# A change to a kernel

A Trainium2 kernel in Tile for eight cores. Each change is traced through the code before it is run; then its result is given, and at the end why.

## The inputs

From the reference program:

~~~python
D_MODEL = 2048
BATCH = 1
SEQ = 256
DEPTH = 1
N_MIXERS = 3
N_HEADS = 16
HEAD_DIM = D_MODEL // N_HEADS
D_FF = 4 * D_MODEL
CONV_WIDTH = 31
MOBA_BLOCK = 256
MOBA_TOPK = 3
MOBA_Q_CHUNK = 16
FOX_Q_BLOCK = 128
NORM_EPS = 1e-6
NEG_INF = -1e30
LAYER_MIXERS = tuple(i % N_MIXERS for i in range(DEPTH))
N_CONV = LAYER_MIXERS.count(0)
N_MOBA = LAYER_MIXERS.count(1)
N_FOX = LAYER_MIXERS.count(2)
kernel_name = 'hybrid_conv_moba_fox_decoder'
_drawn_inputs = setup_float32
def setup_float32(seed: int = 0) -> dict:
    key = jax.random.key(0)
    ks = iter(jax.random.split(key, 32))
    d = D_MODEL
    sd = d ** -0.5
    return {
        'x': _normal(next(ks), (BATCH, SEQ, d), 1.0),
        'c': _normal(next(ks), (BATCH, d), 1.0),
        'norm1_g': 1.0 + _normal(next(ks), (DEPTH, d), 0.02),
        'norm2_g': 1.0 + _normal(next(ks), (DEPTH, d), 0.02),
        'mod_w': _normal(next(ks), (DEPTH, d, 6 * d), 0.5 * sd),
        'mod_b': _normal(next(ks), (DEPTH, 6 * d), 0.02),
        'mlp_w1': _normal(next(ks), (DEPTH, d, D_FF), sd),
        'mlp_w2': _normal(next(ks), (DEPTH, D_FF, d), D_FF ** -0.5),
        'conv_w_in': _normal(next(ks), (N_CONV, d, 2 * d), sd),
        'conv_b_in': _normal(next(ks), (N_CONV, 2 * d), 0.02),
        'conv_dw_w': _normal(next(ks), (N_CONV, CONV_WIDTH, d), CONV_WIDTH ** -0.5),
        'conv_dw_b': _normal(next(ks), (N_CONV, d), 0.02),
        'conv_ln_g': 1.0 + _normal(next(ks), (N_CONV, d), 0.02),
        'conv_ln_b': _normal(next(ks), (N_CONV, d), 0.02),
        'conv_w_out': _normal(next(ks), (N_CONV, d, d), sd),
        'conv_b_out': _normal(next(ks), (N_CONV, d), 0.02),
        'moba_w_qkv': _normal(next(ks), (N_MOBA, d, 3 * d), sd),
        'moba_q_g': 1.0 + _normal(next(ks), (N_MOBA, HEAD_DIM), 0.02),
        'moba_k_g': 1.0 + _normal(next(ks), (N_MOBA, HEAD_DIM), 0.02),
        'moba_w_o': _normal(next(ks), (N_MOBA, d, d), sd),
        'fox_w_in': _normal(next(ks), (N_FOX, d, 4 * d + N_HEADS), sd),
        'fox_b_f': 2.0 + _normal(next(ks), (N_FOX, N_HEADS), 0.5),
        'fox_q_g': 1.0 + _normal(next(ks), (N_FOX, HEAD_DIM), 0.02),
        'fox_k_g': 1.0 + _normal(next(ks), (N_FOX, HEAD_DIM), 0.02),
        'fox_w_o': _normal(next(ks), (N_FOX, d, d), sd),
    }
def setup_float32(seed=0):
    import zlib
    import numpy as np
    out = dict(_drawn_inputs(seed))
    spreads = {}
    factors = {'norm1_g': 4.607,
     'norm2_g': 3.335,
     'conv_b_in': 4.783,
     'conv_ln_g': 4.246,
     'conv_ln_b': 4.767,
     'conv_b_out': 2.942,
     'conv_dw_b': 7.004}
    for name, (base, spread) in spreads.items():
        noise = np.random.default_rng([zlib.crc32(name.encode()), seed]).standard_normal(out[name].shape)
        drawn = base * np.exp(spread * noise) if base else spread * noise
        out[name] = jnp.asarray(drawn.astype(out[name].dtype))
    for name, factor in factors.items():
        out[name] = (out[name] * factor).astype(out[name].dtype)
    return out
def setup_inputs():
    return {k: jnp.asarray(v).astype(jnp.bfloat16) for k, v in setup_float32(0).items()}
~~~

## The kernel

This version passes the check below.

~~~python
from concourse import mybir
import concourse.bass as bass
from concourse.masks import make_identity
BF = mybir.dt.bfloat16
F32 = mybir.dt.float32
AF = mybir.ActivationFunctionType
OP = mybir.AluOpType
AX = mybir.AxisListType
GROUPS = [list(range(8))]
ALL = ("core_a", "core_b", "hbm")
TAPS = 31
EPS = 1e-6
R_DW, R_MODB, R_BIN, R_N1, R_N2, R_DWB, R_LNG, R_LNB, R_BOUT, NROWS = 0, 31, 37, 39, 40, 41, 42, 43, 44, 45
def input_shard_spec():
    return {
        "x": (None, None, ALL),
        "norm1_g": (None, ALL),
        "norm2_g": (None, ALL),
        "conv_dw_w": (None, None, ALL),
        "conv_dw_b": (None, ALL),
        "conv_ln_g": (None, ALL),
        "conv_ln_b": (None, ALL),
        "conv_b_out": (None, ALL),
        "conv_w_out": (None, None, ALL),
        "mlp_w1": (None, None, ALL),
        "mlp_w2": (None, ALL, None),
    }
def sync_dep(tc, frm, to, reason):
    tc.add_manual_dep(
        frm.ins, to.ins.name,
        mybir.DependencyInfo(mybir.DependencyClass.Sync, mybir.DependencyReason.DATA),
        reason=reason,
    )
def kernel(tc, ins, outs):
    ET = mybir.EngineType
    with (
        tc.sbuf_pool(name="wts", bufs=1) as wp,
        tc.sbuf_pool(name="act", bufs=1) as ap,
        tc.sbuf_pool(name="tmp", bufs=2) as tp,
        tc.psum_pool(name="acc", bufs=6) as accp,
        tc.psum_pool(name="misc", bufs=2) as mp,
        tc.manual_schedule(engines={ET.PE, ET.Activation, ET.DVE, ET.Pool, ET.SP}),
    ):
        build(tc, ins, outs[0], wp, ap, tp, accp, mp)
def build(tc, ins, out, wp, ap, tp, accp, mp):
    nc = tc.nc
    V, A, T, P, S = nc.vector, nc.scalar, nc.tensor, nc.gpsimd, nc.sync
    if True:
        def acc(name):
            return accp.tile([128, 512], F32, tag="acc", name=name)
        def misc(name, dt=F32, cols=512):
            return mp.tile([128, cols], dt, tag="misc", name=name)
        def small(name, n=2):
            return ap.tile([128, n], F32, name=name)
        x_own = ap.tile([128, 2, 256], BF, name="x_own")
        c_row = ap.tile([16, 128], BF, name="c_row")
        crow = ap.tile([40, 256], BF, name="crow")
        crow2 = ap.tile([5, 256], BF, name="crow2")
        S.dma_start(out=x_own[:], in_=ins["x"][0].rearrange("(b p) d -> p b d", p=128))
        A.dma_start(out=c_row[:], in_=ins["c"][0].rearrange("(k p) -> k p", p=128))
        pid = S.partition_id()
        dummy = small("dummy", 1)
        V.memset(dummy[:], 0.0)
        A.activation(dummy[:], dummy[:], AF.Silu)
        ident = ap.tile([128, 128], BF, name="ident")
        make_identity(nc, ident[:])
        cpad = ap.tile([128, 16, 32], BF, name="cpad")
        V.memset(cpad[:], 0.0)
        ones_c = ap.tile([128, 1], BF, name="ones_c")
        V.memset(ones_c[:], 1.0 / 2048)
        ones_f = small("ones_f", 1)
        V.memset(ones_f[:], 1.0)
        u_pad = ap.tile([128, 2, 288], BF, name="u_pad")
        V.memset(u_pad[:, :, 0:32], 0.0)
        hs = ap.tile([128, 2, 258], BF, name="hs")
        V.memset(hs[:, :, 257:258], 0.0)
        shpad = ap.tile([128, 16, 32], BF, name="shpad")
        V.memset(shpad[:], 0.0)
        identf = ap.tile([128, 128], F32, name="identf")
        V.tensor_copy(identf[:], ident[:])
        id32 = ap.tile([128, 32], BF, name="id32")
        with nc.allow_low_precision("a 0/1 pattern"):
            V.tensor_reduce(id32[:], ident[:].rearrange("p (j c) -> p c j", j=4), AX.X, OP.add)
        modSC = wp.tile([128, 16, 256], BF, tag="ma", name="modSC")
        modSH = wp.tile([128, 16, 256], BF, tag="mb", name="modSH")
        w_in = wp.tile([128, 16, 2, 256], BF, tag="w16", name="w_in")
        w_out = wp.tile([128, 16, 256], BF, name="w_out")
        modG1 = wp.tile([128, 16, 256], BF, name="modG1")
        w1 = wp.tile([128, 16, 1024], BF, name="w1")
        mw = ins["mod_w"][0].rearrange("(k p) n -> p k n", p=128)
        loads = []
        LIMIT = 3 * 512 * 1024
        def load(dst, src, gate=None):
            d = S.dma_start(out=dst, in_=src)
            n = 2
            for e in dst.shape:
                n *= e
            tot = n
            for dd, m in reversed(loads):
                tot += m
                if tot > LIMIT:
                    sync_dep(tc, d, dd, "throttle")
                    break
            if gate is not None:
                sync_dep(tc, d, gate, "exchange first")
            loads.append((d, n))
            return d
        def load_mod(dst, chunk, gate=None):
            for q in range(2):
                load(dst[:, 8 * q:8 * q + 8, :], mw[:, 8 * q:8 * q + 8, bass.ds(pid * 256 + 2048 * chunk, 256)],
                     gate if q == 0 else None)
        wi = ins["conv_w_in"][0].rearrange("(k p) (h n) -> p k h n", p=128, h=2)
        def load_win(k0, k1, gate=None):
            for h in range(2):
                load(w_in[:, k0:k1, h, :], wi[:, k0:k1, h, bass.ds(pid * 256, 256)], gate)
                gate = None
        wo = ins["conv_w_out"][0].rearrange("(k p) n -> p k n", p=128)
        w1r = ins["mlp_w1"][0].rearrange("(k p) n -> p k n", p=128)
        w1v = w1r.rearrange("p (r i) n -> p i r n", i=2)
        w1t = w1.rearrange("p (r i) n -> p i r n", i=2)
        w2r = ins["mlp_w2"][0].rearrange("(k p) n -> p k n", p=128)
        S.dma_start(out=crow[R_MODB:R_MODB + 6, :],
                    in_=ins["mod_b"][0].rearrange("(j d) -> j d", j=6)[:, bass.ds(pid * 256, 256)])
        S.dma_start(out=crow[R_N1:R_N1 + 1, :], in_=ins["norm1_g"][:, :])
        load_mod(modSC, 1)
        S.dma_start(out=crow[R_DW:R_DW + 31, :], in_=ins["conv_dw_w"][0])
        S.dma_start(out=crow[R_BIN:R_BIN + 2, :],
                    in_=ins["conv_b_in"][0].rearrange("(j d) -> j d", j=2)[:, bass.ds(pid * 256, 256)])
        ex = ap.tile([128, 4096], BF, name="ex")
        xT_all = ex.rearrange("p (r j t) -> p r j t", r=8, j=2)
        v_all = ex.rearrange("p (j r t) -> p j r t", r=8, j=2)
        o_all = ex.rearrange("p (q r t) -> p q r t", r=8, q=2)
        sx_all = ap.tile([128, 8, 2], F32, name="sx_all")
        m_all = ap.tile([128, 8, 2], F32, name="m_all")
        sh_all = ap.tile([128, 8, 2], F32, name="sh_all")
        ln_all = ap.tile([128, 8, 4], F32, name="ln_all")
        h_all = ap.tile([128, 2, 8, 258], BF, name="h_all")
        s2_all = ap.tile([128, 8, 2], F32, name="s2_all")
        recv = ap.tile([128, 2, 8, 256], BF, name="recv")
        with tc.collective(
            replica_groups=GROUPS, sems=18,
            shared_outs=[ex[:], sx_all[:], m_all[:], sh_all[:], ln_all[:], h_all[:], s2_all[:], recv[:]],
        ) as cc:
            sems = list(cc.sems)
            def gather(dst, src, pattern="R p f -> S p R f"):
                sem = sems.pop(0)
                n = cc.remote_dma_broadcast_einops(dst, src, remote_sem=sem, repeat=pattern)
                cc.wait_inc(sem, n, acquire=[dst])
            def mv_part(ps, w, n, lhs, ks):
                for k in ks:
                    g = k % 4
                    T.matmul(ps[32 * g:32 * g + 32, 0:n], lhsT=lhs[:, k, :], rhs=w[:, k, 0:n],
                             start=(k < 4), stop=(k >= 12), tile_position=(0, 32 * g))
            def mv_rows(ps, n, name):
                rows = tp.tile([128, 512], F32, tag="mrows", name="mr_" + name)
                A.copy(rows[:, 0:n], ps[:, 0:n])
                return rows
            def mv_cols(rows, n, name):
                cp = misc("mc_" + name)
                for b in range(n // 128):
                    T.matmul(cp[:, b:b + 1], lhsT=rows[:, 128 * b:128 * b + 128], rhs=ones_f[:], start=True, stop=True)
                return cp
            def modvec(w, name):
                ps = misc("mv_" + name)
                mv_part(ps, w, 256, cpad, range(16))
                return mv_cols(mv_rows(ps, 256, name), 256, name)
            def row_bcast(ps, col0, col):
                T.transpose(ps[:, col0:col0 + 128], col.to_broadcast([128, 128]), identf[:])
            def rstd_cols(dst, mean_sq, name):
                t = small("rt_" + name)
                V.tensor_scalar(t[:], mean_sq, EPS, None, OP.add)
                A.activation(t[:], t[:], AF.Sqrt)
                V.reciprocal(dst, t[:])
            xT = ap.tile([128, 2, 256], BF, name="xT")
            xps = misc("xps", BF, 1024)
            for j in range(2):
                for b in range(2):
                    T.transpose(xps[:, 256 * j + 128 * b:256 * j + 128 * b + 128],
                                x_own[:, b, 128 * j:128 * j + 128], ident[:])
            cps = misc("cps", BF, 1024)
            T.transpose(cps[:, 0:16], c_row[:], ident[0:16, 0:16])
            A.activation(cpad[:, :, 0], cps[:, 0:16], AF.Silu)
            xT_copy = V.tensor_copy(xT[:], xps[:, 0:512].rearrange("p (j t) -> p j t", j=2))
            gather(xT_all[:].rearrange("p r j t -> p r (j t)"), xT[:].rearrange("p j t -> p (j t)"))
            sx = small("sx")
            junk = ap.tile([128, 256], F32, name="junk")
            for b in range(2):
                A.activation(junk[:], x_own[:, b, :], AF.Square, scale=2048 ** -0.5, accum_out=sx[:, b:b + 1])
            gather(sx_all[:], sx[:])
            A.activation(dummy[:], dummy[:], AF.Sqrt)
            load_win(0, 2, xT_copy)
            ccol = ap.tile([128, 2, NROWS], F32, name="ccol")
            def con(row, j=None):
                return ccol[:, :, row] if j is None else ccol[:, j, row:row + 1]
            kps = misc("kps", BF, 1024)
            for j in range(2):
                T.transpose(kps[:, 64 * j:64 * j + 40], crow[:, 128 * j:128 * j + 128], ident[0:40, 0:40])
            V.tensor_copy(ccol[:, :, 0:40], kps[:, 0:128].rearrange("p (j n) -> p j n", j=2)[:, :, 0:40])
            mA = modvec(modSC, "sc1")
            mcol = small("mcol")
            m1 = small("m1")
            V.tensor_scalar(m1[:], con(R_MODB + 1), 1.0, None, OP.add)
            V.tensor_tensor(mcol[:], mA[:, 0:2], m1[:], OP.add)
            m_op = V.tensor_tensor(mcol[:], mcol[:], con(R_N1), OP.mult)
            gather(m_all[:], mcol[:])
            load_win(2, 5, m_op)
            load_win(5, 8)
            load_mod(modSH, 0)
            load_win(8, 12)
            load_win(12, 16)
            for r, n in ((R_N2, "norm2_g"), (R_DWB, "conv_dw_b"),
                         (R_LNG, "conv_ln_g"), (R_LNB, "conv_ln_b"), (R_BOUT, "conv_b_out")):
                S.dma_start(out=crow2[r - 40:r - 39, :], in_=ins[n][:, :])
            diag = ap.tile([128, 2, TAPS, 32], BF, name="diag")
            for j in range(2):
                P.tensor_tensor(diag[:, j], id32[:].unsqueeze(1).to_broadcast([128, TAPS, 32]),
                                ccol[:, j, R_DW:R_DW + TAPS].unsqueeze(2).to_broadcast([128, TAPS, 32]), OP.mult)
            sxt = small("sxt")
            V.tensor_reduce(sxt[:], sx_all[:].rearrange("p r b -> p b r"), AX.X, OP.add)
            r1 = small("r1")
            rstd_cols(r1[:], sxt[:], "x")
            A.activation(dummy[:], dummy[:], AF.Sigmoid)
            rps = misc("rps")
            for b in range(2):
                row_bcast(rps, 128 * b, r1[:, b:b + 1])
            rstd1 = ap.tile([128, 256], F32, name="rstd1")
            V.tensor_copy(rstd1[:], rps[:, 0:256])
            xg = ap.tile([128, 8, 2, 256], BF, name="xg")
            for r in range(8):
                for j in range(2):
                    V.scalar_tensor_tensor(xg[:, r, j, :], xT_all[:, r, j, :], m_all[:, r, j:j + 1], rstd1[:],
                                           OP.mult, OP.mult)
            u_ps = {}
            for j in range(2):
                for h in range(2):
                    u_ps[h, j] = acc(f"u{h}{j}")
            def s1(j, h, k):
                T.matmul(u_ps[h, j][:, 0:256], lhsT=w_in[:, k, h, 128 * j:128 * j + 128],
                         rhs=xg[:, k // 2, k % 2, :], start=(k == 0), stop=(k == 15))
            def s1_k(ks):
                for k in ks:
                    for j in range(2):
                        for h in range(2):
                            s1(j, h, k)
            s1_k(range(8))
            mS = modvec(modSH, "sh1")
            shcol = small("shcol")
            V.tensor_tensor(shcol[:], mS[:, 0:2], con(R_MODB + 0), OP.add)
            gather(sh_all[:], shcol[:])
            V.tensor_copy(shpad[:, :, 0], sh_all[:].rearrange("p r j -> p (r j)"))
            s1_k(range(8, 12))
            kps2 = misc("kps2", BF, 1024)
            for j in range(2):
                T.transpose(kps2[:, 8 * j:8 * j + 5], crow2[:, 128 * j:128 * j + 128], ident[0:5, 0:5])
            V.tensor_copy(ccol[:, :, 40:45], kps2[:, 0:16].rearrange("p (j n) -> p j n", j=2)[:, :, 0:5])
            win_f = w_in[:].rearrange("p k h n -> p k (h n)")
            bps = misc("bps")
            mv_part(bps, win_f, 512, shpad, range(12))
            for k in range(12, 16):
                for h in (1, 0):
                    s1(0, h, k)
            mv_part(bps, win_f, 512, shpad, range(12, 16))
            brow = mv_rows(bps, 512, "b")
            for k in range(12, 16):
                for h in (1, 0):
                    s1(1, h, k)
            bcs = mv_cols(brow, 512, "b")
            bcol = small("bcol", 4)
            V.tensor_tensor(bcol[:].rearrange("p (h j) -> p j h", h=2),
                            bcs[:, 0:4].rearrange("p (h j) -> p j h", h=2), ccol[:, :, R_BIN:R_BIN + 2], OP.add)
            for q in range(2):
                load(w_out[:, 8 * q:8 * q + 8, :], wo[:, 8 * q:8 * q + 8, :])
            load_mod(modG1, 2)
            modB = [wp.tile([128, 16, 256], BF, tag=("ma", "mb")[q], name=f"modB{q}") for q in range(2)]
            sg = [ap.tile([128, 256], F32, name=f"sg{j}") for j in range(2)]
            for j in range(2):
                A.activation(sg[j][:], u_ps[1, j][:, 0:256], AF.Sigmoid, bias=bcol[:, 2 + j:3 + j])
            A.activation(dummy[:], dummy[:], AF.Sqrt)
            pts, cvs = [], []
            for j in range(2):
                glu_op = V.scalar_tensor_tensor(u_pad[:, j, 30:286], u_ps[0, j][:, 0:256], bcol[:, j:j + 1], sg[j][:],
                                                OP.add, OP.mult)
                cps = [acc(f"cp{j}{q}") for q in range(4)]
                for s in range(8):
                    for i in range(4):
                        for g in range(4):
                            k = 4 * s + g
                            if k < TAPS:
                                T.matmul(cps[i][32 * g:32 * g + 32, 0:256], lhsT=diag[32 * i:32 * i + 32, j, k, :],
                                         rhs=u_pad[32 * i:32 * i + 32, j, k:k + 256],
                                         start=(s == 0), stop=(k + 4 >= TAPS), tile_position=(32 * i, 32 * g))
                pt = ap.tile([128, 1024], BF, name=f"pt{j}")
                pts.append((pt, cps))
            load_mod(modB[0], 4, glu_op)
            vf = ap.tile([128, 2, 256], F32, name="vf")
            st_ps = misc("st_ps")
            first = True
            for j in range(2):
                pt, cps = pts[j]
                for i in range(4):
                    (A.copy if i % 2 == 0 else V.tensor_copy)(pt[:, 256 * i:256 * i + 256], cps[i][:, 0:256])
                cv = misc(f"cv{j}")
                for i in range(4):
                    T.matmul(cv[32 * i:32 * i + 32, 0:256], lhsT=id32[:], rhs=pt[:, 256 * i:256 * i + 256],
                             start=True, stop=True, tile_position=(0, 32 * i))
                v16 = tp.tile([128, 256], BF, tag="v16", name="v16")
                q16 = tp.tile([128, 256], BF, tag="q16", name="q16")
                V.tensor_scalar(v16[:], cv[:, 0:256], con(R_DWB, j), None, OP.add)
                q_op = A.activation(q16[:], cv[:, 0:256], AF.Square, bias=con(R_DWB, j))
                A.activation(vf[:, j, :], cv[:, 0:256], AF.Identity, bias=con(R_DWB, j))
                for s, src in enumerate((v16, q16)):
                    for b in range(2):
                        cidx = 4 * j + 2 * s + b
                        T.matmul(st_ps[:, cidx:cidx + 1], lhsT=src[:, 128 * b:128 * b + 128], rhs=ones_c[:],
                                 start=True, stop=True)
            st = small("st", 4)
            V.tensor_copy(st[:], st_ps[:, 0:4])
            V.tensor_tensor(st[:], st[:], st_ps[:, 4:8], OP.add)
            gather(ln_all[:], st[:])
            lt = small("lt", 4)
            V.tensor_reduce(lt[:], ln_all[:].rearrange("p r b -> p b r"), AX.X, OP.add)
            mu2 = small("mu2")
            V.tensor_tensor(mu2[:], lt[:, 0:2], lt[:, 0:2], OP.mult)
            var = small("var")
            V.tensor_tensor(var[:], lt[:, 2:4], mu2[:], OP.subtract)
            V.tensor_scalar(var[:], var[:], 0.0, EPS, OP.max, OP.add)
            sd = small("sd")
            A.activation(sd[:], var[:], AF.Sqrt)
            A.activation(dummy[:], dummy[:], AF.Silu)
            lps = misc("lps")
            for b in range(2):
                row_bcast(lps, 128 * b, lt[:, b:b + 1])
            z = [ap.tile([128, 256], F32, name=f"z{j}") for j in range(2)]
            rl = small("rl")
            V.reciprocal(rl[:], sd[:])
            lps2 = misc("lps2")
            for b in range(2):
                row_bcast(lps2, 128 * b, rl[:, b:b + 1])
            for j in range(2):
                V.tensor_tensor(z[j][:], vf[:, j, :], lps[:, 0:256], OP.subtract)
            vT = ap.tile([128, 2, 256], BF, name="vT")
            for j in range(2):
                V.tensor_tensor(z[j][:], z[j][:], lps2[:, 0:256], OP.mult)
                v_op = A.activation(vT[:, j, :], z[j][:], AF.Silu, bias=con(R_LNB, j), scale=con(R_LNG, j))
                gather(v_all[:, j], vT[:, j, :])
            A.activation(dummy[:], dummy[:], AF.Sqrt)
            load_mod(modB[1], 3, v_op)
            for q in range(2):
                load(w1t[:, 0, 2 * q:2 * q + 2, :], w1v[:, 0, 2 * q:2 * q + 2, :])
            mG1 = modvec(modG1, "g1")
            g1p = small("g1p")
            V.scalar_tensor_tensor(g1p[:], mG1[:, 0:2], 1.0, con(R_MODB + 2), OP.add, OP.add)
            gb = small("gb")
            V.tensor_tensor(gb[:], g1p[:], con(R_BOUT), OP.mult)
            xb = ap.tile([128, 2, 256], F32, name="xb")
            for i in range(2):
                V.tensor_scalar(xb[:, i, :], xT[:, i, :], gb[:, i:i + 1], None, OP.add)
            mB = modvec(modB[0], "sc2")
            sc2 = small("sc2")
            V.tensor_tensor(sc2[:], mB[:, 0:2], con(R_MODB + 4), OP.add)
            gs2 = small("gs2")
            V.scalar_tensor_tensor(gs2[:], sc2[:], 1.0, con(R_N2), OP.add, OP.mult)
            gg = small("gg")
            V.tensor_tensor(gg[:], g1p[:], gs2[:], OP.mult)
            xbg = ap.tile([128, 2, 256], F32, name="xbg")
            for i in range(2):
                V.tensor_scalar(xbg[:, i, :], xb[:, i, :], gs2[:, i:i + 1], None, OP.mult)
            y_ps = [acc(f"y{i}") for i in range(2)]
            def wout_mm(i, j, r):
                T.matmul(y_ps[i][:, 0:256], lhsT=w_out[:, 2 * r + j, 128 * i:128 * i + 128], rhs=v_all[:, j, r, :],
                         start=(j == 0 and r == 0), stop=(j == 1 and r == 7))
            for r in range(8):
                for i in range(2):
                    wout_mm(i, 0, r)
            ps = misc("mv_sh2")
            mv_part(ps, modB[1], 256, cpad, range(16))
            sh2r = mv_rows(ps, 256, "sh2")
            for r in range(8):
                wout_mm(0, 1, r)
            mB = mv_cols(sh2r, 256, "sh2")
            V.tensor_tensor(hs[:, :, 256], mB[:, 0:2], con(R_MODB + 3), OP.add)
            for r in range(8):
                wout_mm(1, 1, r)
            x1T = ap.tile([128, 2, 256], F32, name="x1T")
            s2_ps = misc("s2_ps")
            for i in range(2):
                h_op = V.scalar_tensor_tensor(hs[:, i, 0:256], y_ps[i][:, 0:256], gg[:, i:i + 1], xbg[:, i, :],
                                              OP.mult, OP.add)
                gather(h_all[:, i], hs[:, i, :])
            for i in range(2):
                V.scalar_tensor_tensor(x1T[:, i, :], y_ps[i][:, 0:256], g1p[:, i:i + 1], xb[:, i, :], OP.mult, OP.add)
                sq = tp.tile([128, 256], BF, tag="sq", name="sq")
                A.activation(sq[:], x1T[:, i, :], AF.Square)
                for b in range(2):
                    T.matmul(s2_ps[:, 2 * i + b:2 * i + b + 1], lhsT=sq[:, 128 * b:128 * b + 128], rhs=ones_c[:],
                             start=True, stop=True)
            s2 = small("s2")
            V.tensor_copy(s2[:], s2_ps[:, 0:2])
            V.tensor_tensor(s2[:], s2[:], s2_ps[:, 2:4], OP.add)
            gather(s2_all[:], s2[:])
            gate = h_op
            for i in range(2):
                for q in range(2 * (1 - i), 4):
                    load(w1t[:, i, 2 * q:2 * q + 2, :], w1v[:, i, 2 * q:2 * q + 2, :], gate)
                    gate = None
            w2t = [wp.tile([128, 4, 2048], BF, tag=("w16", "w2b")[q], name=f"w2_{q}") for q in range(2)]
            modG2 = wp.tile([128, 16, 256], BF, tag="ma", name="modG2")
            for f in range(8):
                load(w2t[f // 4][:, f % 4, :], w2r[:, f, :])
            load_mod(modG2, 5)
            x1t = ap.tile([128, 2, 256], F32, name="x1t")
            for b in range(2):
                xp = misc("xp")
                for i in range(2):
                    T.transpose(xp[:, 128 * i:128 * i + 128], x1T[:, i, 128 * b:128 * b + 128], identf[:])
                V.tensor_copy(x1t[:, b, :], xp[:, 0:256])
            u2 = ap.tile([128, 8, 256], BF, name="u2")
            def w1_mm(ps, f, i, r, start, stop):
                T.matmul(ps[:, 0:257], lhsT=w1[:, 2 * r + i, 128 * f:128 * f + 128], rhs=h_all[:, i, r, 0:257],
                         start=start, stop=stop)
            rstd2 = ap.tile([128, 256], F32, name="rstd2")
            def w1_post(ps, f):
                b = tp.tile([128, 1], F32, tag="b1", name="b1")
                z = tp.tile([128, 256], F32, tag="z1", name="z1")
                V.tensor_copy(b[:], ps[:, 256:257])
                V.tensor_tensor(z[:], ps[:, 0:256], rstd2[:], OP.mult)
                V.tensor_scalar(z[:], z[:], b[:], 0.0, OP.add, OP.max)
                A.activation(u2[:, f, :], z[:], AF.Square)
            f_ps = [acc(f"f{f}") for f in range(6)]
            for r in range(8):
                for f in range(6):
                    w1_mm(f_ps[f], f, 0, r, r == 0, False)
            s2t = small("s2t")
            V.tensor_reduce(s2t[:], s2_all[:].rearrange("p r b -> p b r"), AX.X, OP.add)
            r2 = small("r2")
            rstd_cols(r2[:], s2t[:], "2")
            r2ps = misc("r2ps")
            for b in range(2):
                row_bcast(r2ps, 128 * b, r2[:, b:b + 1])
            V.tensor_copy(rstd2[:], r2ps[:, 0:256])
            for f in range(6):
                for r in range(8):
                    w1_mm(f_ps[f], f, 1, r, False, r == 7)
                w1_post(f_ps[f], f)
            for f in range(6, 8):
                ps = acc(f"f{f}")
                for i in range(2):
                    for r in range(8):
                        w1_mm(ps, f, i, r, i == 0 and r == 0, i == 1 and r == 7)
                w1_post(ps, f)
            part = ap.tile([128, 2, 8, 256], BF, name="part")
            w2v = [w[:].rearrange("p k (s c) -> p k s c", s=8) for w in w2t]
            def w2_mm(ps, f, b, s0, ns, c0, nc_):
                T.matmul(ps[:], lhsT=u2[:, f, 128 * b:128 * b + 128],
                         rhs=w2v[f // 4][:, f % 4, s0:s0 + ns, c0:c0 + nc_], start=(f == 0), stop=(f == 7))
            def evac(n, dst, ps):
                (A.copy if n % 2 == 0 else V.tensor_copy)(dst, ps)
            def send_piece(b, c0, n):
                sem = sems.pop(0)
                rv, pt_ = recv[:, b, :, c0:c0 + n], part[:, b, :, c0:c0 + n]
                inc = cc.remote_dma_broadcast_einops(rv, pt_, remote_sem=sem, rearrange="R p S f -> S p R f")
                cc.wait_inc(sem, inc, acquire=[rv])
            def finish_piece(b, c0, n):
                sp = misc("sum")
                for r in range(8):
                    T.matmul(sp[:, 0:n], lhsT=ident[:], rhs=recv[:, b, r, c0:c0 + n], start=(r == 0), stop=(r == 7))
                ft = tp.tile([128, 256], F32, tag="ft", name="ft")
                V.tensor_tensor(ft[:, 0:n], sp[:, 0:n], g2b[:, c0:c0 + n], OP.mult)
                fo = tp.tile([128, 256], BF, tag="fo", name="fo")
                V.tensor_tensor(fo[:, 0:n], ft[:, 0:n], x1t[:, b, c0:c0 + n], OP.add)
                gather(o_all[:, b, :, c0:c0 + n], fo[:, 0:n])
            def store(b):
                S.dma_start(out=out[0, 128 * b:128 * b + 128, :].rearrange("p (r c) -> p r c", r=8), in_=o_all[:, b])
            def half(h):
                for g in range(2):
                    ps = acc(f"o1{h}{g}")
                    for f in range(8):
                        w2_mm(ps, f, 1, 4 * g, 4, 128 * h, 128)
                    evac(g, part[:, 1, 4 * g:4 * g + 4, 128 * h:128 * h + 128],
                         ps[:].rearrange("p (s c) -> p s c", s=4))
                send_piece(1, 128 * h, 128)
            ps0 = [acc(f"o0{g}") for g in range(4)]
            for f in range(8):
                for g in range(4):
                    w2_mm(ps0[g], f, 0, 2 * g, 2, 0, 256)
            for g in range(4):
                evac(g, part[:, 0, 2 * g:2 * g + 2, :].rearrange("p s c -> p (s c)"), ps0[g][:])
            send_piece(0, 0, 256)
            half(0)
            mG2 = modvec(modG2, "g2")
            g2p = small("g2p")
            V.scalar_tensor_tensor(g2p[:], mG2[:, 0:2], 1.0, con(R_MODB + 5), OP.add, OP.add)
            g2ps = misc("g2ps")
            for i in range(2):
                row_bcast(g2ps, 128 * i, g2p[:, i:i + 1])
            g2b = ap.tile([128, 256], F32, name="g2b")
            V.tensor_copy(g2b[:], g2ps[:, 0:256])
            finish_piece(0, 0, 256)
            store(0)
            half(1)
            finish_piece(1, 0, 128)
            finish_piece(1, 128, 128)
            store(1)
~~~

## The check

Each version is built for the chip and then run in the instruction-level simulator with its race detector on. The run must end, and the outputs must be finite and agree with the reference within bounds. A version can fail by a data race, a semaphore race, a deadlock, NaN or inf, wrong values, a read of memory that it has not written, or a refusal by the build. The simulator fills memory that was never written with NaN and refuses most reads of bytes that still belong to an earlier tile. Tile gives a tile its slot at its first write; tiles of one tag take their slots in the order in which the code first writes them, while other ready work may be reordered; a deadlock over slots is found when the kernel is built.

## Change 1, to the kernel above

~~~diff
--- before.py
+++ after.py
@@ -10,7 +10,7 @@
 ALL = ("core_a", "core_b", "hbm")
 TAPS = 31
 EPS = 1e-6
-R_DW, R_MODB, R_BIN, R_N1, R_N2, R_DWB, R_LNG, R_LNB, R_BOUT, NROWS = 0, 31, 37, 39, 40, 41, 42, 43, 44, 45
+R_DW, R_BIN, R_MODB, R_N1, R_N2, R_DWB, R_LNG, R_LNB, R_BOUT, NROWS = 0, 31, 33, 39, 40, 41, 42, 43, 44, 45
 def input_shard_spec():
     return {
         "x": (None, None, ALL),
@@ -54,9 +54,10 @@
             return ap.tile([128, n], F32, name=name)
         x_own = ap.tile([128, 2, 256], BF, name="x_own")
         c_row = ap.tile([16, 128], BF, name="c_row")
-        crow = ap.tile([40, 256], BF, name="crow")
+        crow = ap.tile([33, 256], BF, name="crow")
+        crow1 = ap.tile([7, 256], BF, name="crow1")
         crow2 = ap.tile([5, 256], BF, name="crow2")
-        S.dma_start(out=x_own[:], in_=ins["x"][0].rearrange("(b p) d -> p b d", p=128))
+        A.dma_start(out=x_own[:], in_=ins["x"][0].rearrange("(b p) d -> p b d", p=128))
         A.dma_start(out=c_row[:], in_=ins["c"][0].rearrange("(k p) -> k p", p=128))
         pid = S.partition_id()
         dummy = small("dummy", 1)
@@ -64,6 +65,8 @@
         A.activation(dummy[:], dummy[:], AF.Silu)
         ident = ap.tile([128, 128], BF, name="ident")
         make_identity(nc, ident[:])
+        zero16 = ap.tile([128, 256], BF, name="zero16")
+        V.memset(zero16[:], 0.0)
         cpad = ap.tile([128, 16, 32], BF, name="cpad")
         V.memset(cpad[:], 0.0)
         ones_c = ap.tile([128, 1], BF, name="ones_c")
@@ -71,7 +74,7 @@
         ones_f = small("ones_f", 1)
         V.memset(ones_f[:], 1.0)
         u_pad = ap.tile([128, 2, 288], BF, name="u_pad")
-        V.memset(u_pad[:, :, 0:32], 0.0)
+        V.memset(u_pad[:], 0.0)
         hs = ap.tile([128, 2, 258], BF, name="hs")
         V.memset(hs[:, :, 257:258], 0.0)
         shpad = ap.tile([128, 16, 32], BF, name="shpad")
@@ -81,6 +84,8 @@
         id32 = ap.tile([128, 32], BF, name="id32")
         with nc.allow_low_precision("a 0/1 pattern"):
             V.tensor_reduce(id32[:], ident[:].rearrange("p (j c) -> p c j", j=4), AX.X, OP.add)
+        sel = ap.tile([128, 4, 32], BF, name="sel")
+        V.tensor_copy(sel[:], ident[:].rearrange("p (g c) -> p g c", g=4))
         modSC = wp.tile([128, 16, 256], BF, tag="ma", name="modSC")
         modSH = wp.tile([128, 16, 256], BF, tag="mb", name="modSH")
         w_in = wp.tile([128, 16, 2, 256], BF, tag="w16", name="w_in")
@@ -119,10 +124,11 @@
         w1v = w1r.rearrange("p (r i) n -> p i r n", i=2)
         w1t = w1.rearrange("p (r i) n -> p i r n", i=2)
         w2r = ins["mlp_w2"][0].rearrange("(k p) n -> p k n", p=128)
-        S.dma_start(out=crow[R_MODB:R_MODB + 6, :],
+        load_mod(modSC, 1)
+        S.dma_start(out=crow1[0:6, :],
                     in_=ins["mod_b"][0].rearrange("(j d) -> j d", j=6)[:, bass.ds(pid * 256, 256)])
-        S.dma_start(out=crow[R_N1:R_N1 + 1, :], in_=ins["norm1_g"][:, :])
-        load_mod(modSC, 1)
+        S.dma_start(out=crow1[6:7, :], in_=ins["norm1_g"][:, :])
+        load_win(0, 2)
         S.dma_start(out=crow[R_DW:R_DW + 31, :], in_=ins["conv_dw_w"][0])
         S.dma_start(out=crow[R_BIN:R_BIN + 2, :],
                     in_=ins["conv_b_in"][0].rearrange("(j d) -> j d", j=2)[:, bass.ds(pid * 256, 256)])
@@ -146,6 +152,10 @@
                 sem = sems.pop(0)
                 n = cc.remote_dma_broadcast_einops(dst, src, remote_sem=sem, repeat=pattern)
                 cc.wait_inc(sem, n, acquire=[dst])
+            def warm(n):
+                ps = misc("warm")
+                for _ in range(n):
+                    T.matmul(ps[:, 0:256], lhsT=ident[:], rhs=zero16[:], start=True, stop=True)
             def mv_part(ps, w, n, lhs, ks):
                 for k in ks:
                     g = k % 4
@@ -171,6 +181,11 @@
                 V.tensor_scalar(t[:], mean_sq, EPS, None, OP.add)
                 A.activation(t[:], t[:], AF.Sqrt)
                 V.reciprocal(dst, t[:])
+            sx = small("sx")
+            junk = ap.tile([128, 256], F32, name="junk")
+            for b in range(2):
+                A.activation(junk[:], x_own[:, b, :], AF.Square, scale=2048 ** -0.5, accum_out=sx[:, b:b + 1])
+            gather(sx_all[:], sx[:])
             xT = ap.tile([128, 2, 256], BF, name="xT")
             xps = misc("xps", BF, 1024)
             for j in range(2):
@@ -180,41 +195,44 @@
             cps = misc("cps", BF, 1024)
             T.transpose(cps[:, 0:16], c_row[:], ident[0:16, 0:16])
             A.activation(cpad[:, :, 0], cps[:, 0:16], AF.Silu)
-            xT_copy = V.tensor_copy(xT[:], xps[:, 0:512].rearrange("p (j t) -> p j t", j=2))
+            A.activation(dummy[:], dummy[:], AF.Sqrt)
+            V.tensor_copy(xT[:], xps[:, 0:512].rearrange("p (j t) -> p j t", j=2))
             gather(xT_all[:].rearrange("p r j t -> p r (j t)"), xT[:].rearrange("p j t -> p (j t)"))
-            sx = small("sx")
-            junk = ap.tile([128, 256], F32, name="junk")
-            for b in range(2):
-                A.activation(junk[:], x_own[:, b, :], AF.Square, scale=2048 ** -0.5, accum_out=sx[:, b:b + 1])
-            gather(sx_all[:], sx[:])
-            A.activation(dummy[:], dummy[:], AF.Sqrt)
-            load_win(0, 2, xT_copy)
             ccol = ap.tile([128, 2, NROWS], F32, name="ccol")
             def con(row, j=None):
                 return ccol[:, :, row] if j is None else ccol[:, j, row:row + 1]
-            kps = misc("kps", BF, 1024)
-            for j in range(2):
-                T.transpose(kps[:, 64 * j:64 * j + 40], crow[:, 128 * j:128 * j + 128], ident[0:40, 0:40])
-            V.tensor_copy(ccol[:, :, 0:40], kps[:, 0:128].rearrange("p (j n) -> p j n", j=2)[:, :, 0:40])
-            mA = modvec(modSC, "sc1")
-            mcol = small("mcol")
+            def const_cols(rows, n, r0, name):
+                kps = misc("kps_" + name, BF, 1024)
+                for j in range(2):
+                    T.transpose(kps[:, 64 * j:64 * j + n], rows[:, 128 * j:128 * j + 128], ident[0:n, 0:n])
+                V.tensor_copy(ccol[:, :, r0:r0 + n], kps[:, 0:128].rearrange("p (j n) -> p j n", j=2)[:, :, 0:n])
+            warm(16)
+            ps = misc("mv_sc1")
+            mv_part(ps, modSC, 256, cpad, range(8))
+            const_cols(crow1, 7, R_MODB, "1")
+            mv_part(ps, modSC, 256, cpad, range(8, 16))
             m1 = small("m1")
             V.tensor_scalar(m1[:], con(R_MODB + 1), 1.0, None, OP.add)
+            mA = mv_cols(mv_rows(ps, 256, "sc1"), 256, "sc1")
+            mcol = small("mcol")
             V.tensor_tensor(mcol[:], mA[:, 0:2], m1[:], OP.add)
             m_op = V.tensor_tensor(mcol[:], mcol[:], con(R_N1), OP.mult)
             gather(m_all[:], mcol[:])
             load_win(2, 5, m_op)
             load_win(5, 8)
+            load_win(8, 12)
             load_mod(modSH, 0)
-            load_win(8, 12)
-            load_win(12, 16)
+            load_win(12, 14)
+            load_win(14, 16)
             for r, n in ((R_N2, "norm2_g"), (R_DWB, "conv_dw_b"),
                          (R_LNG, "conv_ln_g"), (R_LNB, "conv_ln_b"), (R_BOUT, "conv_b_out")):
                 S.dma_start(out=crow2[r - 40:r - 39, :], in_=ins[n][:, :])
-            diag = ap.tile([128, 2, TAPS, 32], BF, name="diag")
-            for j in range(2):
-                P.tensor_tensor(diag[:, j], id32[:].unsqueeze(1).to_broadcast([128, TAPS, 32]),
+            diag = ap.tile([128, 2, 32, 32], BF, name="diag")
+            P.memset(diag[:, :, TAPS, :], 0.0)
+            for j in range(2):
+                P.tensor_tensor(diag[:, j, 0:TAPS], id32[:].unsqueeze(1).to_broadcast([128, TAPS, 32]),
                                 ccol[:, j, R_DW:R_DW + TAPS].unsqueeze(2).to_broadcast([128, TAPS, 32]), OP.mult)
+            warm(4)
             sxt = small("sxt")
             V.tensor_reduce(sxt[:], sx_all[:].rearrange("p r b -> p b r"), AX.X, OP.add)
             r1 = small("r1")
@@ -225,6 +243,7 @@
                 row_bcast(rps, 128 * b, r1[:, b:b + 1])
             rstd1 = ap.tile([128, 256], F32, name="rstd1")
             V.tensor_copy(rstd1[:], rps[:, 0:256])
+            warm(8)
             xg = ap.tile([128, 8, 2, 256], BF, name="xg")
             for r in range(8):
                 for j in range(2):
@@ -242,29 +261,32 @@
                     for j in range(2):
                         for h in range(2):
                             s1(j, h, k)
-            s1_k(range(8))
-            mS = modvec(modSH, "sh1")
+            s1_k(range(5))
+            const_cols(crow, 33, R_DW, "0")
+            s1_k(range(5, 10))
+            ps = misc("mv_sh1")
+            mv_part(ps, modSH, 256, cpad, range(16))
+            sh1r = mv_rows(ps, 256, "sh1")
+            s1_k(range(10, 12))
+            mS = mv_cols(sh1r, 256, "sh1")
             shcol = small("shcol")
             V.tensor_tensor(shcol[:], mS[:, 0:2], con(R_MODB + 0), OP.add)
             gather(sh_all[:], shcol[:])
             V.tensor_copy(shpad[:, :, 0], sh_all[:].rearrange("p r j -> p (r j)"))
-            s1_k(range(8, 12))
-            kps2 = misc("kps2", BF, 1024)
-            for j in range(2):
-                T.transpose(kps2[:, 8 * j:8 * j + 5], crow2[:, 128 * j:128 * j + 128], ident[0:5, 0:5])
-            V.tensor_copy(ccol[:, :, 40:45], kps2[:, 0:16].rearrange("p (j n) -> p j n", j=2)[:, :, 0:5])
+            s1_k(range(12, 14))
             win_f = w_in[:].rearrange("p k h n -> p k (h n)")
             bps = misc("bps")
             mv_part(bps, win_f, 512, shpad, range(12))
-            for k in range(12, 16):
+            for k in range(14, 16):
                 for h in (1, 0):
                     s1(0, h, k)
             mv_part(bps, win_f, 512, shpad, range(12, 16))
             brow = mv_rows(bps, 512, "b")
-            for k in range(12, 16):
+            for k in range(14, 16):
                 for h in (1, 0):
                     s1(1, h, k)
             bcs = mv_cols(brow, 512, "b")
+            const_cols(crow2, 5, R_N2, "2")
             bcol = small("bcol", 4)
             V.tensor_tensor(bcol[:].rearrange("p (h j) -> p j h", h=2),
                             bcs[:, 0:4].rearrange("p (h j) -> p j h", h=2), ccol[:, :, R_BIN:R_BIN + 2], OP.add)
@@ -276,43 +298,40 @@
             for j in range(2):
                 A.activation(sg[j][:], u_ps[1, j][:, 0:256], AF.Sigmoid, bias=bcol[:, 2 + j:3 + j])
             A.activation(dummy[:], dummy[:], AF.Sqrt)
-            pts, cvs = [], []
-            for j in range(2):
-                glu_op = V.scalar_tensor_tensor(u_pad[:, j, 30:286], u_ps[0, j][:, 0:256], bcol[:, j:j + 1], sg[j][:],
-                                                OP.add, OP.mult)
-                cps = [acc(f"cp{j}{q}") for q in range(4)]
+            pts = []
+            for j in range(2):
+                V.scalar_tensor_tensor(u_pad[:, j, 30:286], u_ps[0, j][:, 0:256], bcol[:, j:j + 1], sg[j][:],
+                                       OP.add, OP.mult)
+                cps = [(misc if j == 1 and i > 1 else acc)(f"cp{j}{i}") for i in range(4)]
                 for s in range(8):
                     for i in range(4):
-                        for g in range(4):
-                            k = 4 * s + g
-                            if k < TAPS:
-                                T.matmul(cps[i][32 * g:32 * g + 32, 0:256], lhsT=diag[32 * i:32 * i + 32, j, k, :],
-                                         rhs=u_pad[32 * i:32 * i + 32, j, k:k + 256],
-                                         start=(s == 0), stop=(k + 4 >= TAPS), tile_position=(32 * i, 32 * g))
-                pt = ap.tile([128, 1024], BF, name=f"pt{j}")
+                        T.matmul(cps[i][:, 0:259], lhsT=diag[32 * i:32 * i + 32, j, 4 * s:4 * s + 4, :],
+                                 rhs=u_pad[32 * i:32 * i + 32, j, 4 * s:4 * s + 259],
+                                 start=(s == 0), stop=(s == 7), tile_position=(32 * i, 0))
+                pt = ap.tile([128, 4, 260], BF, name=f"pt{j}")
                 pts.append((pt, cps))
-            load_mod(modB[0], 4, glu_op)
             vf = ap.tile([128, 2, 256], F32, name="vf")
-            st_ps = misc("st_ps")
-            first = True
+            st_ps = acc("st_ps")
             for j in range(2):
                 pt, cps = pts[j]
                 for i in range(4):
-                    (A.copy if i % 2 == 0 else V.tensor_copy)(pt[:, 256 * i:256 * i + 256], cps[i][:, 0:256])
-                cv = misc(f"cv{j}")
-                for i in range(4):
-                    T.matmul(cv[32 * i:32 * i + 32, 0:256], lhsT=id32[:], rhs=pt[:, 256 * i:256 * i + 256],
-                             start=True, stop=True, tile_position=(0, 32 * i))
+                    e_op = (A.copy if i % 2 == 0 else V.tensor_copy)(pt[:, i, 0:259], cps[i][:, 0:259])
+                cv = acc(f"cv{j}")
+                for g in range(4):
+                    for i in range(4):
+                        T.matmul(cv[32 * i:32 * i + 32, 0:256], lhsT=sel[:, g, :], rhs=pt[:, i, g:g + 256],
+                                 start=(g == 0), stop=(g == 3), tile_position=(0, 32 * i))
                 v16 = tp.tile([128, 256], BF, tag="v16", name="v16")
                 q16 = tp.tile([128, 256], BF, tag="q16", name="q16")
                 V.tensor_scalar(v16[:], cv[:, 0:256], con(R_DWB, j), None, OP.add)
-                q_op = A.activation(q16[:], cv[:, 0:256], AF.Square, bias=con(R_DWB, j))
+                A.activation(q16[:], cv[:, 0:256], AF.Square, bias=con(R_DWB, j))
                 A.activation(vf[:, j, :], cv[:, 0:256], AF.Identity, bias=con(R_DWB, j))
                 for s, src in enumerate((v16, q16)):
                     for b in range(2):
                         cidx = 4 * j + 2 * s + b
                         T.matmul(st_ps[:, cidx:cidx + 1], lhsT=src[:, 128 * b:128 * b + 128], rhs=ones_c[:],
                                  start=True, stop=True)
+            load_mod(modB[0], 4, e_op)
             st = small("st", 4)
             V.tensor_copy(st[:], st_ps[:, 0:4])
             V.tensor_tensor(st[:], st[:], st_ps[:, 4:8], OP.add)
@@ -337,16 +356,14 @@
             for b in range(2):
                 row_bcast(lps2, 128 * b, rl[:, b:b + 1])
             for j in range(2):
-                V.tensor_tensor(z[j][:], vf[:, j, :], lps[:, 0:256], OP.subtract)
+                z_op = V.tensor_tensor(z[j][:], vf[:, j, :], lps[:, 0:256], OP.subtract)
             vT = ap.tile([128, 2, 256], BF, name="vT")
             for j in range(2):
                 V.tensor_tensor(z[j][:], z[j][:], lps2[:, 0:256], OP.mult)
                 v_op = A.activation(vT[:, j, :], z[j][:], AF.Silu, bias=con(R_LNB, j), scale=con(R_LNG, j))
                 gather(v_all[:, j], vT[:, j, :])
             A.activation(dummy[:], dummy[:], AF.Sqrt)
-            load_mod(modB[1], 3, v_op)
-            for q in range(2):
-                load(w1t[:, 0, 2 * q:2 * q + 2, :], w1v[:, 0, 2 * q:2 * q + 2, :])
+            load_mod(modB[1], 3, z_op)
             mG1 = modvec(modG1, "g1")
             g1p = small("g1p")
             V.scalar_tensor_tensor(g1p[:], mG1[:, 0:2], 1.0, con(R_MODB + 2), OP.add, OP.add)
@@ -367,7 +384,7 @@
                 V.tensor_scalar(xbg[:, i, :], xb[:, i, :], gs2[:, i:i + 1], None, OP.mult)
             y_ps = [acc(f"y{i}") for i in range(2)]
             def wout_mm(i, j, r):
-                T.matmul(y_ps[i][:, 0:256], lhsT=w_out[:, 2 * r + j, 128 * i:128 * i + 128], rhs=v_all[:, j, r, :],
+                return T.matmul(y_ps[i][:, 0:256], lhsT=w_out[:, 2 * r + j, 128 * i:128 * i + 128], rhs=v_all[:, j, r, :],
                          start=(j == 0 and r == 0), stop=(j == 1 and r == 7))
             for r in range(8):
                 for i in range(2):
@@ -376,7 +393,7 @@
             mv_part(ps, modB[1], 256, cpad, range(16))
             sh2r = mv_rows(ps, 256, "sh2")
             for r in range(8):
-                wout_mm(0, 1, r)
+                y_op = wout_mm(0, 1, r)
             mB = mv_cols(sh2r, 256, "sh2")
             V.tensor_tensor(hs[:, :, 256], mB[:, 0:2], con(R_MODB + 3), OP.add)
             for r in range(8):
@@ -398,9 +415,9 @@
             V.tensor_copy(s2[:], s2_ps[:, 0:2])
             V.tensor_tensor(s2[:], s2[:], s2_ps[:, 2:4], OP.add)
             gather(s2_all[:], s2[:])
-            gate = h_op
+            gate = y_op
             for i in range(2):
-                for q in range(2 * (1 - i), 4):
+                for q in range(4):
                     load(w1t[:, i, 2 * q:2 * q + 2, :], w1v[:, i, 2 * q:2 * q + 2, :], gate)
                     gate = None
             w2t = [wp.tile([128, 4, 2048], BF, tag=("w16", "w2b")[q], name=f"w2_{q}") for q in range(2)]
@@ -438,8 +455,11 @@
             for b in range(2):
                 row_bcast(r2ps, 128 * b, r2[:, b:b + 1])
             V.tensor_copy(rstd2[:], r2ps[:, 0:256])
+            for r in range(6):
+                for f in range(6):
+                    w1_mm(f_ps[f], f, 1, r, False, False)
             for f in range(6):
-                for r in range(8):
+                for r in (6, 7):
                     w1_mm(f_ps[f], f, 1, r, False, r == 7)
                 w1_post(f_ps[f], f)
             for f in range(6, 8):
@@ -471,22 +491,28 @@
                 gather(o_all[:, b, :, c0:c0 + n], fo[:, 0:n])
             def store(b):
                 S.dma_start(out=out[0, 128 * b:128 * b + 128, :].rearrange("p (r c) -> p r c", r=8), in_=o_all[:, b])
-            def half(h):
+            def evac_half(h, ps):
                 for g in range(2):
-                    ps = acc(f"o1{h}{g}")
-                    for f in range(8):
-                        w2_mm(ps, f, 1, 4 * g, 4, 128 * h, 128)
                     evac(g, part[:, 1, 4 * g:4 * g + 4, 128 * h:128 * h + 128],
-                         ps[:].rearrange("p (s c) -> p s c", s=4))
+                         ps[g][:].rearrange("p (s c) -> p s c", s=4))
                 send_piece(1, 128 * h, 128)
             ps0 = [acc(f"o0{g}") for g in range(4)]
-            for f in range(8):
+            ps1 = [acc(f"o10{g}") for g in range(2)]
+            for f in range(7):
                 for g in range(4):
                     w2_mm(ps0[g], f, 0, 2 * g, 2, 0, 256)
+                for g in range(2):
+                    w2_mm(ps1[g], f, 1, 4 * g, 4, 0, 128)
             for g in range(4):
+                w2_mm(ps0[g], 7, 0, 2 * g, 2, 0, 256)
                 evac(g, part[:, 0, 2 * g:2 * g + 2, :].rearrange("p s c -> p (s c)"), ps0[g][:])
             send_piece(0, 0, 256)
-            half(0)
+            for g in range(2):
+                w2_mm(ps1[g], 7, 1, 4 * g, 4, 0, 128)
+            evac_half(0, ps1)
+            ps2 = [acc(f"o11{g}") for g in range(2)]
+            for f in range(8):
+                w2_mm(ps2[0], f, 1, 0, 4, 128, 128)
             mG2 = modvec(modG2, "g2")
             g2p = small("g2p")
             V.scalar_tensor_tensor(g2p[:], mG2[:, 0:2], 1.0, con(R_MODB + 5), OP.add, OP.add)
@@ -497,7 +523,9 @@
             V.tensor_copy(g2b[:], g2ps[:, 0:256])
             finish_piece(0, 0, 256)
             store(0)
-            half(1)
+            for f in range(8):
+                w2_mm(ps2[1], f, 1, 4, 4, 128, 128)
+            evac_half(1, ps2)
             finish_piece(1, 0, 128)
             finish_piece(1, 128, 128)
             store(1)
~~~

### Trace

1. The diff, in order.
- Row constants: `R_BIN` 31, `R_MODB` 33.
- `crow` becomes 33 rows and `crow1` 7 rows. `x_own` is loaded from the ACT queue.
- New `zero16`, `sel`; the memset of `u_pad` covers all of it.
- `mod_b` and `norm1_g` go to `crow1` after `load_mod(modSC, 1)`; `load_win(0, 2)` loses its gate and moves up.
- New `warm(n)`, tag `misc`.
- `sx` and its gather move ahead of `xT`; the Sqrt dummy moves.
- `const_cols` replaces the `kps` block: called for `crow1` early, `crow` inside stage 1, `crow2` after `bcs`.
- `load_win` pieces and `modSH` are reordered; `diag` gets a 32nd tap, zeroed on Pool.
- Stage 1 is split at 5, 10, 12, 14; `mv_rows` and `mv_cols` of `sh1` are separated.
- Convolution: 128-column weights, 259 output columns, `cp12` and `cp13` in `misc`; `st_ps` and `cv` in `acc`; `pt` is `[128, 4, 260]`.
- Gates become `e_op`, `z_op`, `y_op`; the early `w1` loads move to the later loop.
- `w1_mm` second half is split; `half` is replaced by `evac_half`, with `ps1` and `ps2`.

2. Row layout. `crow` receives taps in rows 0..30 and `conv_b_in` in rows 31..32, which is all 33 rows. `crow1[0:6]` and `crow1[6:7]` fill 7 rows. `const_cols(crow1, 7, R_MODB, "1")` writes columns 33..39, so `R_N1` = 39 is norm1. `crow2` goes to 40..44. Together 0..44 equals `NROWS`, and the numbering agrees.

3. Odd transposes. The outputs have 33, 7 and 5 bf16 columns starting at 64*j. The Trainium skill's PSUM page says that an odd count of 2-byte elements zeroes the half-word after the last element. That is column 64*j+n, while the copy reads `[:, :, 0:n]`. Nothing reads the zeroed slot.

4. Who writes `ccol` before each read? In code order the first writer is `const_cols(crow1, 7, R_MODB, "1")`, columns 33..39. `m1` reads column 34, and `m_op` reads 39: both written. Next comes `P.tensor_tensor(diag[:, j, 0:TAPS], ... ccol[:, j, R_DW:R_DW + TAPS]...)`, which reads columns 0..30 for j=0 and j=1. Which line has written columns 0..30 by then? The old block wrote `ccol[:, :, 0:40]` before this point, and the diff removes it. The only new writer is `const_cols(crow, 33, R_DW, "0")`, after `s1_k(range(5))`, below the `sxt`, `rps`, `rstd1` and `xg` code. `crow` itself holds raw rows and is not what Pool reads.

5. Could dependency tracking turn the order round? Tile derives dependencies from the access history in code order. The Pool read has no earlier writer of columns 0..30, and the later DVE copy overlaps what Pool reads, so it becomes a write after a read and waits for Pool. The code also runs under `tc.manual_schedule` for PE, ACT, DVE, Pool and SP. The late copy is therefore held behind the read, and nothing brings it forward. The name `ccol` is one `ap` tile with `bufs=1`, with no earlier holder visible. Pool multiplies `id32` by bytes that nothing in the program has written: NaN fill in the simulator, and 0 times NaN is NaN as well. The finding is a read of never-written memory, on every schedule.

6. Is it harmless downstream? No: `diag[32 * i:32 * i + 32, j, 4 * s:4 * s + 4, :]` is the stationary operand of every convolution matmul, so those bytes reach `cps`, `pt`, `cv` and onward. The added `P.memset(diag[:, :, TAPS, :], 0.0)` covers tap 31 only.

7. Convolution shapes. At s=0 the `u_pad` slice is 0:259; s=3 gives 12:271; s=7 gives 28:287, inside 288, and the full memset covers it. Output group g holds tap 4s+g over 259 columns, and `pt[:, i, g:g + 256]` with `sel[:, g, :]` shifts by g; for g=3 the slice ends at 259. `sel` picks partition 32g+c. Each row tile i has its own bank, so no two row tiles share one.

8. PSUM slots. Four `u` tiles leave two `acc` slots for `cp00` and `cp01`; `cp02`, `cp03`, `cp10` and `cp11` take the four `u` slots, which the two sigmoids and the two GLUs free. `cp12` and `cp13` take both `misc` slots once `bcs` and `kps_2` are read. `cv0` needs one `cp0` slot, all four of which are evacuated before it. In the tail, `ps0` 4 plus `ps1` 2 fills `acc` after `f6` and `f7` are consumed, and `ps2` reuses evacuated `ps0` slots. No cycle appears.

9. Gates on SP. `m_op` needs `modSC` and `crow1`, issued earlier. `e_op` needs `w_in`, `modSH` and `crow2`, also earlier on SP. `z_op` needs the layer-norm gather only. `y_op` needs `w_out`, and the PE work before it needs `modB[1]`, both issued above. These close by issue order with each DMA's own wait. The gather count is unchanged.

10. `warm` writes a `misc` tile that nothing reads; `zero16` and `ident` are memset or built before it. `zero16`, `sel`, `crow1` and the widened `pt` and `diag` add under 2 KiB per partition.

11. Forecast: one certain fault, the Pool build of `diag` reading `ccol` columns 0..30 ahead of their only writer. It precedes the NaN that it would spread to the outputs, so the unwritten read ranks first, with NaN as its consequence. The slot, gate and shape questions closed.

Verdict before the run: it reads memory that it has not written, or goes out of bounds (chance of passing: 3 in 100).

### Result

The version read memory that it had not written, or went out of bounds.

~~~text
concourse.bass_interp.WorkerFailure: Worker process crashed during simulation: 3 (exit code 1), 5 (exit code 1), 8 (exit code 1)
Worker 3 raised RuntimeError: Attempt to read data for sbuf tensor ccol_192 (id: 40) accessed memory that's uninitialized
(The other workers' errors are in this exception's `raised`, and on stderr.)
~~~

## Trying a fix

Step 4 of the trace found it. The tile `ccol` named by worker 3 is what the Pool build of `diag` reads in columns 0..30, before `const_cols(crow, 33, R_DW, "0")`. A repair must put that writer first; moving the Pool products below it keeps the late transpose that the change wanted.

~~~diff
--- before.py
+++ after.py
@@ -230,7 +230,4 @@
             diag = ap.tile([128, 2, 32, 32], BF, name="diag")
             P.memset(diag[:, :, TAPS, :], 0.0)
-            for j in range(2):
-                P.tensor_tensor(diag[:, j, 0:TAPS], id32[:].unsqueeze(1).to_broadcast([128, TAPS, 32]),
-                                ccol[:, j, R_DW:R_DW + TAPS].unsqueeze(2).to_broadcast([128, TAPS, 32]), OP.mult)
             warm(4)
             sxt = small("sxt")
@@ -264,4 +261,7 @@
             s1_k(range(5))
             const_cols(crow, 33, R_DW, "0")
+            for j in range(2):
+                P.tensor_tensor(diag[:, j, 0:TAPS], id32[:].unsqueeze(1).to_broadcast([128, TAPS, 32]),
+                                ccol[:, j, R_DW:R_DW + TAPS].unsqueeze(2).to_broadcast([128, TAPS, 32]), OP.mult)
             s1_k(range(5, 10))
             ps = misc("mv_sh1")
~~~

Columns 0..32 are written before Pool reads 0..30, and both products still precede the convolution. Pool now waits for a copy behind `s1_k(range(5))`, which needs only gathers and loads issued earlier, so no wait cycle forms before the `sh_all` gather. No tile or semaphore is added. The remaining risk is a fault in the reshaped convolution or the `misc` and `acc` slots that the early stop hid; the recount of both closes, so that weighs little. Chance of passing: 86 in 100.

The patched version passed the check.

The pass confirms that the unwritten read is gone and that no slot, shape or gate fault lay behind it in the simulator; it was not run on a chip. The patch cures the fault: the products use written taps. It gives up only their early start on Pool, which now wait for the DVE copy. By the code, calling `const_cols(crow, 33, R_DW, "0")` ahead of the early products would also serve, giving up its late place in stage 1.

## Why change 1 failed

The deciding rule is in the check: a version fails by a read of memory that it has not written. In Tile, dependencies come from access history, so a writer traced later can only wait for the reader. Before the change, one copy filled `ccol[:, :, 0:40]`, taps included, ahead of the Pool products; that protected this read.

By the code, the result on a chip would be wrong too: the products would use whatever bytes lay there instead of the taps, and every convolution matmul takes `diag` as its weights (not run).

The trace in hindsight. The forecast was right. Step 4 decided it, and step 5 showed that tracking cannot reverse the order.

Step 9 is false in "needs the layer-norm gather only": `z_op` subtracts `lps[:, 0:256]` from `vf[:, j, :]`, so it also needs the `vf` that ACT wrote from `cv`. Nothing hung on it.

Recounted: step 7's slices end at 287 inside 288, and step 10's additions are 512 + 256 + 512 + 64 + 128 = 1472 bytes. The pass of the patched version, which moves only the two Pool products and keeps every other edit of change 1, settles in the simulator the doubts on slots, gates, odd transposes and shapes. The NaN spread of steps 5 and 6 was not run, since the read was refused first.

To carry over. When one write that filled many columns of a constants tile is split into several calls placed at different points, list each reader's columns and check that every one of them is written by code traced before the reader.
